# A change to a kernel

A Trainium2 kernel in Tile. Each change is traced through the code before it is run; then its result is given, and at the end why.

## The inputs

From the reference program:

~~~python
D_MODEL = 1024
BATCH = 1
SEQ = 256
DEPTH = 1
HG_HEADS = 4
HG_KDIM = 128
HG_VDIM = 128
HG_KWIDTH = HG_HEADS * HG_KDIM
HG_WIDTH = HG_HEADS * HG_VDIM
DA_HEADS = 4
DA_HEAD_DIM = 64
DA_WIDTH = DA_HEADS * 2 * DA_HEAD_DIM
MIX_WIDTH = HG_WIDTH + DA_WIDTH
IN_SIZES = (HG_KWIDTH, HG_KWIDTH, HG_WIDTH, HG_WIDTH, DA_WIDTH, DA_WIDTH, DA_WIDTH)
IN_WIDTH = sum(IN_SIZES)
D_FF = -(-8 * D_MODEL // (3 * 256)) * 256
CHUNK = 64
Q_BLOCK = 128
EPS = 1e-6
N_MOD = 6
GLA_HEADS = 4
GLA_DK = 128
GLA_DV = 256
GLA_QK = GLA_HEADS * GLA_DK
GLA_V = GLA_HEADS * GLA_DV
GLA_GATE_RANK = 16
GLA_GATE_TEMP = 16.0
RET_HEADS = 4
RET_DK = 256
RET_DV = 512
RET_QK = RET_HEADS * RET_DK
RET_V = RET_HEADS * RET_DV
ROPE_BASE = 10000.0
IN_SPLITS = (GLA_QK, GLA_QK, GLA_V, GLA_V, GLA_GATE_RANK, RET_QK, RET_QK, RET_V, RET_V, D_MODEL, D_MODEL)
D_IN = sum(IN_SPLITS)
N_GROUPS = 4
EXPERTS_PER_GROUP = 8
N_EXPERTS = N_GROUPS * EXPERTS_PER_GROUP
TOP_K_IN_GROUP = 2
EXPERT_HIDDEN = 512
def setup_inputs(seed=0):
    out = dict(first_inputs(seed))
    for name, value in second_inputs(seed + 1).items():
        if name != "x":
            out[name + "_2"] = value
    return out
def setup_inputs(seed=0):
    import zlib
    import numpy as np
    out = dict(_drawn_inputs(seed))
    spreads = {}
    factors = {'hgrn_gnorm_w': 3.169,
     'diff_lambda_k1': 5.668,
     'diff_lambda_q2': 5.68,
     'diff_subln_w': 7.13,
     'norm2_w': 5.772,
     'gla_norm_w_2': 11.398,
     'ret_norm_w_2': 11.847,
     'router_group_b_2': 9.086,
     'norm_ffn_w_2': 3.438,
     'router_expert_b_2': 8.0}
    for name, (base, spread) in spreads.items():
        noise = np.random.default_rng([zlib.crc32(name.encode()), seed]).standard_normal(out[name].shape)
        drawn = base * np.exp(spread * noise) if base else spread * noise
        out[name] = __import__('jax').numpy.asarray(drawn.astype(out[name].dtype))
    for name, factor in factors.items():
        out[name] = (out[name] * factor).astype(out[name].dtype)
    return out
~~~

## The kernel

This version passes the check below. Parts that the changes do not touch are left out, as marked.

~~~python
from contextlib import ExitStack
import concourse.bass as bass
import concourse.tile as tile
from concourse import mybir
from concourse._compat import with_exitstack
F32 = mybir.dt.float32
F32R = mybir.dt.float32r
I32 = mybir.dt.int32
AF = mybir.ActivationFunctionType
ALU = mybir.AluOpType
AX = mybir.AxisListType
PSUM = bass.MemoryType.PSUM
EPS = 1e-6
D = 1024
# ... lines 15 to 17 left out
NE = 32
NR = 4
NST = 7
# ... lines 21 to 23 left out
PIECES = ((0, 512), (512, 256), (768, 256))
# ... lines 25 to 40 left out
def _constants():
# ... lines 42 to 46 left out
    for n, m in enumerate(LEVELS):
# ... lines 48 to 53 left out
    for b, heads in enumerate(((0, 1, 2, 3), (0, 1, 2, 3))):
# ... lines 55 to 70 left out
def rows(a):
    return a.rearrange("t (p c) -> t p c", c=8)
def perm(a):
    return a.rearrange("t (c p) -> t p c", c=8)
# ... lines 75 to 83 left out
class Net:
    def __init__(self, ctx, tc, t, out, cap=64):
# ... lines 86 to 89 left out
        self.ps = ent(tc.tile_pool(name="ps", bufs=8, space=PSUM))
        self.st = ent(tc.tile_pool(name="st", bufs=NST))
    def psum(self):
        return self.ps.tile([128, 512], F32, name="acc")[:, :]
    def w4(self, dt=F32, n=1024):
        return self.p4.tile([128, n], dt, name="w4", tag="w4")[:, :]
# ... lines 96 to 103 left out
    def load(self, view, c, n):
        t = self.st.tile([128, 2048], F32, name="stage", tag="stage")
# ... lines 106 to 126 left out
    def push(self, st, shape, parts, cb=None, rot=False, now=False, low=None):
        nc = self.nc
        n = shape[0] * shape[1]
        src, pat, kw = st, "p (a b) -> p a b", dict(a=shape[0])
        if rot:
            src, pat, kw = st.rearrange("p c (e two) -> p c two e", two=2), "p (a b c) -> p a b c", dict(a=shape[0], b=2)
# ... lines 133 to 145 left out
    def step(self):
# ... lines 147 to 149 left out
        for i, part in enumerate(u.parts):
            part(u.h, u.l)
# ... lines 152 to 155 left out
        if u.cb and not u.now:
            self.late.append(u.cb)
# ... lines 158 to 162 left out
    def run_late(self):
        late, self.late = self.late, []
        for f in late:
# ... lines 166 to 184 left out
        while (self.main or self.bg) if g is None else (g is self.main or g in self.bg):
            self.pump(1 + len(self.bg))
            self.run_late()
    def part_b(self, h, l, x, c0, nk, f, o, first, last):
        nc = self.nc
        for c in range(nk):
            ws = slice(c * 256 + f * 128, c * 256 + (f + 1) * 128)
            nc.tensor.matmul(o, h[:, ws], x.h[c0 + c], start=first and c == 0, stop=False)
            nc.tensor.matmul(o, h[:, ws], x.l[c0 + c], start=False, stop=False)
            nc.tensor.matmul(o, l[:, ws], x.h[c0 + c], start=False, stop=last and c == nk - 1)
    def part_a(self, p, h, l, x, c0, j0, n, tiles=(0, 1)):
        nc = self.nc
        for j in range(j0, j0 + n):
            c = c0 + j
# ... lines 199 to 204 left out
    def proj_b(self, w, col, ncol, x, cb, rot=False, name=None, start=None):
        for u in range(ncol // 256):
            p = []
            def part(f, p=p, u=u):
                def run(h, l):
                    if start and not u + f:
                        start()
                    if not f:
                        p.append(self.psum())
                    self.part_b(h, l, x, 0, 8, f, p[0][:, f * 256:(f + 1) * 256], True, True)
                return run
            self.push(self.load_b(w, col + 256 * u), (8, 256), [part(0), part(1)],
                      lambda u=u, p=p: (cb(u, p.pop()), u + 1 == ncol // 256 and self.ready.add(name)), rot)
    def proj_a(self, w, col, x, cb, name=None):
        p = []
        def part(c0, j0):
            def run(h, l):
                if not c0 + j0:
                    p.extend([self.psum(), self.psum()])
                self.part_a(p, h, l, x, c0, j0, 2)
            return run
# ... lines 226 to 229 left out
        for c0 in (0, 4):
            self.push(self.load_a(w, c0 * 128, col), (4, 512), [part(c0, 0), part(c0, 2)], done if c0 else None, now=True)
    def rows_a(self, w, nk, x, cb, start=None, before=None, ahead=None, mid=None):
        nc = self.nc
        p = []
        def block(c, j, h, l, ts, qs):
# ... lines 236 to 238 left out
            for t in ts:
                xh, xl = x.h[c][:, t * 128:(t + 1) * 128], x.l[c][:, t * 128:(t + 1) * 128]
                s = [slice(j * 1024 + q * 512, j * 1024 + (q + 1) * 512) for q in range(2)]
# ... lines 242 to 246 left out
        for g in range(0, nk, 2):
            parts = [lambda h, l, c=g + j, j=j: block(c, j, h, l, (0, 1), (0, 1)) for j in range(2)]
            st = self.load(w[g * 128:(g + 2) * 128, :].rearrange("(c p) n -> p c n", p=128), 2, 1024)
            self.push(st, (2, 1024), parts if g + 4 < nk else [])
# ... lines 251 to 259 left out
        held, self.queue = self.queue, []
        ahead and ahead()
        for t in range(2):
            for q in range(2):
                for i, u in enumerate(held):
# ... lines 265 to 275 left out
    def square_half(self, h, junk, ss, q):
        s = slice(q * 512, (q + 1) * 512)
        self.nc.scalar.activation(junk[:, s], h[:, s], AF.Square, accum_out=ss[:, q:q + 1])
    def mean_square(self, junk, src, ss, k):
        self.nc.scalar.activation(junk, src, AF.Square, scale=D ** -0.5, accum_out=ss[:, k:k + 1])
# ... lines 281 to 289 left out
    def mean_eps(self, ss):
# ... lines 291 to 293 left out
        nc.vector.tensor_scalar(v, v, 1.0 / D, EPS, op0=ALU.mult, op1=ALU.add)
# ... lines 295 to 299 left out
    def row_rstd(self, h, junk):
        ss = self.sm(2)
        for q in range(2):
            self.square_half(h, junk, ss, q)
        return self.inv_sqrt(self.mean_eps(ss))
# ... lines 305 to 307 left out
    def norm_tr(self, ps, xn, t):
        for c in range(8):
            i = c % 2
            self.nc.tensor.transpose(ps[c // 2][:, i * 256 + t * 128:i * 256 + (t + 1) * 128],
                                     xn[:, c * 128:(c + 1) * 128], self.ident)
    def norm_cols(self, ps, x, scale, shift=None, c0=0, c1=8):
        nc = self.nc
        for c in range(c0, c1, 2):
# ... lines 316 to 330 left out
    def bcast_row(self, ap, n, dt=F32):
        return bass.AP(tensor=ap.tensor, offset=ap.offset, ap=[[0, 128], [1, n]])
    def load_rows(self, eng, rows):
        rt, r0, c0 = self.w2()[:, :128], 0, sum(r for r, _ in self.col.values())
        for name, o, r in rows:
# ... lines 336 to 341 left out
            self.col[name + str(o) if o else name] = (r, c0 + r0)
            r0 += r
        return rt, c0, r0
    def columns(self, rows):
        nc = self.nc
        rt, c0, r = rows
        p = self.psum()
        nc.tensor.transpose(p[:, :r], rt[:r, :], self.ident[:r, :r])
        nc.vector.tensor_copy(self.cols[:, c0:c0 + r], p[:, :r])
    def c(self, name, i=0, n=1):
        c0 = self.col[name][1] + i
        return self.cols[:, c0:c0 + n]
    def start(self):
# ... lines 355 to 363 left out
        self.ident = cst[:, C_ID:C_ID + 128]
# ... lines 365 to 393 left out
        ps = [self.psum() for _ in range(4)]
# ... lines 395 to 399 left out
        self.acc = [self.open_banks()]
        for i, p in enumerate(ps):
            (nc.vector.tensor_copy if i % 2 else nc.scalar.copy)(tr[i], p)
# ... lines 403 to 406 left out
        ps = [self.psum(), self.psum()]
# ... lines 408 to 410 left out
    def load_ada01(self, n):
        return [self.load_b(self.t["w_ada"][0], part * 1024 + n * 256) for part in (1, 0)]
    def mm_ada01(self, sts):
        p = self.psum()
        for k, st in enumerate(sts):
            for c in range(8):
                j = c % 4
                self.nc.tensor.matmul(p[32 * j:32 * (j + 1), k * 256:(k + 1) * 256], self.spad[:, c, :], st[:, c, :],
# ... lines 419 to 424 left out
    def fin_ada01(self, m, n):
        nc, q = self.nc, self.psum()
        self.fin_ada(q, 0, m)
        s = slice(2 * n, 2 * n + 2)
# ... lines 429 to 431 left out
    def mm_ada(self, sts):
        nc = self.nc
        p = self.psum()
        for k, st in enumerate(sts):
            for j in range(4):
                nc.tensor.matmul(p[32 * j:32 * (j + 1), :], self.spad[:, 4 * k + j, :], st[:, j, :],
# ... lines 438 to 443 left out
    def fin_ada(self, q, o, *ms):
        for n, m in enumerate(ms):
            for i in range(4):
                self.nc.tensor.matmul(q[:, o + n * 4 + i:o + n * 4 + i + 1], m[:, i * 128:(i + 1) * 128], self.ones[:, 0:1], start=True, stop=True)
    def gate_tile(self, part):
        g = self.w4b(int(part == 5))
        a = self.t["b_ada"]
        self.nc.sync.dma_start(g, bass.AP(tensor=a.tensor, offset=a.offset + part * 1024, ap=[[0, 128], [1, 1024]]))
        self.modn[part] = g
    def ada(self, part):
        nc, t = self.nc, self.t
        if part in (2, 5):
            self.gate_tile(part)
        def mm(n):
            return self.mm_ada([self.load_a(t["w_ada"][0], k * 512, part * 1024 + n * 512) for k in range(2)])
        def fin(m):
            q = self.psum()
            if part in (2, 5):
# ... lines 462 to 465 left out
        def add(n, q):
            if part in (2, 5):
                g = self.modn[part][:, n * 512:(n + 1) * 512]
                nc.vector.tensor_add(g, g, q)
            else:
                nc.vector.tensor_add(self.modc[:, part - 1, n * 4:(n + 1) * 4], q[:, :4],
                                     self.c("b_ada3072", (part - 3) * 8 + n * 4, 4))
# ... lines 473 to 486 left out
    def decay_scores(self, q, k, b, es, out):
        nc = self.nc
        f = lambda a, n: a.rearrange("p (b i) -> p b i", i=n)
        at = [self.w2() for _ in range(2)]
        out += at
        for a in at:
            nc.gpsimd.memset(a, 0.0)
# ... lines 494 to 500 stand in the diff
        def expo(d, m):
            for x, sign in zip(halves(d, m), (-es, es)):
                nc.scalar.activation(x, x, AF.Exp, scale=sign)
        def factors(d, m):
            lo, hi = halves(d, m)
            nc.vector.tensor_mul(lo, lo, f(k, 2 * m)[:, :, :m])
            nc.vector.tensor_mul(hi, hi, f(q, 2 * m)[:, :, m:])
        ds = {}
        def ahead(n):
            lv = lambda i: LEVELS[i] if 0 <= i < len(LEVELS) else 0
            if lv(n + 1):
                factors(ds[n + 1], lv(n + 1))
            if lv(n + 2):
                expo(ds[n + 2], lv(n + 2))
            if lv(n + 3):
# ... lines 516 to 522 stand in the diff
        yield
        nc.scalar.activation(gk, gk, AF.Exp, scale=-es)
        nc.vector.tensor_mul(gq, gq, q)
        ahead(-3)
        yield
        nc.vector.tensor_mul(gk, gk, k)
        sx = self.w2()
        g3 = lambda a, h, c: a[:, h * 256 + c * 64:h * 256 + (c + 1) * 64]
        for h in range(4):
            nc.vector.tensor_scalar(sx[:, h * 64:(h + 1) * 64], g3(gk, h, 0), eb[:, h * 4 + 1:h * 4 + 2], None, op0=ALU.mult)
# ... lines 533 to 538 left out
        for i in range(2):
            for h in range(4):
                nc.tensor.matmul(p2[0:64, i * 256 + h * 64:i * 256 + (h + 1) * 64], g3(gk, h, 2 * i), g3(gq, h, 2 * i + 1), start=True, stop=True)
        for h in range(4):
            for c, qs in enumerate((g3(gq, h, 2), sx[:, 256 + h * 64:256 + (h + 1) * 64])):
                for half, ks in enumerate((sx[:, h * 64:(h + 1) * 64], g3(gk, h, 1))):
                    nc.tensor.matmul(px[half * 64:(half + 1) * 64, h * 128 + c * 64:h * 128 + (c + 1) * 64], ks, qs,
                                     start=True, stop=True, tile_position=(0, 64 * half))
        del gk, gq, sx
# ... lines 548 to 557 left out
        for n, m in enumerate(LEVELS):
# ... lines 559 to 579 left out
            def done(m=m, mask=mask, ps=ps):
                for i in range(2):
                    if m:
                        o4 = at[i].rearrange("p (h b i) -> p h b i", h=4, i=2 * m)[:, :, :, m:]
                        p4 = ps[0][:, i * 256:(i + 1) * 256].rearrange("p (h b i) -> p h b i", h=4, i=m)
                        m4 = mask.rearrange("p (b i) -> p b i", i=m)[:, None, :, :].to_broadcast([128, 4, 64 // m, m])
                    else:
                        o4, p4, m4 = f(at[i], 128), f(ps[i], 128), mask[:, None, :].to_broadcast([128, 4, 128])
# ... lines 588 to 596 left out
    def apply_scores(self, at, atx, i, h, o, v):
        nc = self.nc
        s = slice(h * 128, (h + 1) * 128)
# ... lines 600 to 602 left out
    def squares(self, ps, nh):
# ... lines 604 to 606 left out
        for b, p in enumerate(ps):
# ... lines 608 to 611 left out
    def gate(self, ps, nh, r, gate):
# ... lines 613 to 616 left out
        for b, p in enumerate(ps):
            y = self.w2()
            if gate is None:
                nc.vector.tensor_mul(y.rearrange("p (h v) -> p h v", h=per), p.rearrange("p (h v) -> p h v", h=per),
                                     r[:, b * per:(b + 1) * per, None].to_broadcast([128, per, dv]))
            else:
                for h in range(per):
                    s = slice(h * dv, (h + 1) * dv)
                    nc.vector.scalar_tensor_tensor(y[:, s], p[:, s], r[:, b * per + h:b * per + h + 1], gate(b)[:, s],
# ... lines 626 to 628 left out
    def tr(self, y):
        p = self.psum()
        for j in range(y.shape[1] // 128):
            self.nc.tensor.transpose(p[:, j * 128:(j + 1) * 128], y[:, j * 128:(j + 1) * 128], self.ident)
        return p
    def to_xt(self, p, w, dst, c0, i):
# ... lines 635 to 637 left out
        hi, lo = [v(a)[:, :, i * 128:(i + 1) * 128] for a in (dst.h4[c0 // 4], dst.l4[c0 // 4])]
        if n <= 2:
            for j in range(n):
                e = slice(j, 4, n)
# ... lines 642 to 644 left out
        else:
            u = v(self.w2())
            nc.vector.tensor_mul(u, v(p), w[:, :, None].to_broadcast([128, 4, 128]))
            self.split_x(hi, lo, u)
    def first(self):
# ... lines 650 to 659 left out
        loads = [lambda i=i, m=m: nc.sync.dma_start(lv[:, i, :], t[m])
                 for i, m in enumerate(("diff_lambda_q1", "diff_lambda_q2", "diff_lambda_k1", "diff_lambda_k2"))]
        rows = self.load_rows(loads, [
            ("hgrn_lb_logits", 0, 8), ("b_ada", 3072, 16), ("norm2_w", 0, 8), ("hgrn_gnorm_w", 0, 1),
            ("diff_subln_w", 0, 1), ("norm_mix_w_2", 0, 8), ("gla_gk_bias_2", 0, 4), ("gla_norm_w_2", 0, 2),
            ("ret_norm_w_2", 0, 16), ("norm_ffn_w_2", 0, 8), ("norm_final_w_2", 0, 8)])
# ... lines 666 to 669 left out
        def vectors(rows):
            self.columns(rows)
# ... lines 672 to 700 left out
        def hgrn():
# ... lines 702 to 725 left out
            ys = [self.gate([os[i]], 4, r[i], lambda b_, i=i: g[:, i * 512:(i + 1) * 512])[0] for i in range(2)]
# ... lines 727 to 736 left out
        def attention():
            yield from self.need("aq", "ak")
            def weights(n, i, heads):
# ... lines 740 to 744 left out
                for m in range(2):
                    for j, hd in enumerate(heads):
                        r = slice(m * 64, (m + 1) * 64)
# ... lines 748 to 773 left out
            for n, (i, heads) in enumerate(groups):
# ... lines 775 to 814 left out
            for i in range(2):
                nc.vector.tensor_mul(r[i], r[i], r0[i])
                ys.append(self.gate([os[i]], 4, r[i], None)[0])
# ... lines 818 to 823 left out
        def adas():
            for part in (2, 3, 4):
                yield from self.ada(part)
                yield
        def on_f(i, p):
            s = slice(i * 512, (i + 1) * 512)
            nc.scalar.activation(f[:, s], p, AF.Sigmoid)
            for j in range(2):
                hd = 2 * i + j
                s = slice(hd * 256, (hd + 1) * 256)
# ... lines 834 to 836 left out
        acc, tr = self.acc, self.tr_x
        cols = lambda n: self.norm_cols(tr, u, lambda k_: self.a1[:, k_:k_ + 1], lambda k_: self.modc[:, 0, k_:k_ + 1], 2 * n, 2 * n + 2)
        def quarter(qr, n, st, between=None):
            col, cb, name = cbs[n]
            def part(f0):
                def run(wh, wl):
                    if f0 and between:
                        between()
                    if len(acc) <= n:
                        acc.append(self.open_banks())
                    for pairs in (((wh, u.h), (wh, u.l)), ((wl, u.h),)):
                        for f_ in (f0, f0 + 1):
                            o = acc[n][f_ // 2][:, (f_ % 2) * 256:(f_ % 2 + 1) * 256]
                            for c in range(2):
                                ws, kc = slice(c * 512 + f_ * 128, c * 512 + (f_ + 1) * 128), qr * 2 + c
                                for wt, x in pairs:
                                    nc.tensor.matmul(o, wt[:, ws], x[kc], start=False, stop=wt is wl and kc == 7 and f_ % 2 == 1)
                return run
            def done():
                for i in range(2):
                    cb(i, acc[n].pop(0))
                self.ready.add(name)
            self.push(st, (2, 512), [part(0), part(2)], done if qr == 3 else None)
        def quarter_load(qr, n):
            st = self.load(w[qr * 256:(qr + 1) * 256, cbs[n][0]:cbs[n][0] + 512].rearrange("(c p) n -> p c n", p=128), 2, 512)
            two()
            return st
        self.rates = (0,)
        vec = vectors(rows)
# ... lines 866 to 873 left out
        for qr in range(4):
            for n in range(3):
                st = quarter_load(qr, n)
# ... lines 877 to 886 left out
                quarter(qr, n, st, (lambda qr=qr: rest[qr + 1]()) if n == 2 and qr < 3 else None)
# ... lines 888 to 915 left out
        def gate_0():
            ps = []
            def part(f, low):
                def run(wh, wl):
                    if not low:
                        ps.append(self.psum()[:, :256])
                    for c in range(8):
                        ws = slice(c * 256 + f * 128, c * 256 + (f + 1) * 128)
                        for w_, x in ((wh, u2.l),) if low else ((wh, u2.h), (wl, u2.h)):
                            nc.tensor.matmul(ps[f], w_[:, ws], x[c], start=not low and not c and w_ is wh, stop=low and c == 7)
                return run
# ... lines 927 to 931 left out
            self.push(self.load_b(t["w_ffn_gate"][0], 0), (8, 256), [part(f, low) for low in (False, True) for f in range(2)], done, low=nc.gpsimd)
# ... lines 933 to 942 left out
        gate = lambda g0: self.proj_b(t["w_ffn_gate"][0], g0, 256, u2, on_g(g0))
        up = lambda g0: self.proj_b(t["w_ffn_up"][0], g0, 256, u2, on_u(g0))
        def add_gated(i, q_, p, part):
            s = slice(q_ * 512, (q_ + 1) * 512)
            y = self.w2()
            nc.vector.tensor_mul(y, p, self.modn[part][:, s])
# ... lines 949 to 954 left out
        def turn(i):
# ... lines 956 to 964 left out
            part = lambda a, b: a[b // 4].rearrange("p (c t) -> p c t", c=4)[:, :, i * 128:(i + 1) * 128]
# ... lines 966 to 974 left out
            nc.scalar.activation(part(u2.h4, 4), us[1], AF.Copy)
            for b in (0, 4):
                (nc.vector if i else nc.gpsimd).tensor_sub(part(u2.l4, b), us[b // 4], part(u2.h4, b).bitcast(F32))
        def after_mix(i, q_, p):
# ... lines 979 to 981 left out
            for k in range(n):
                o = slice(k * 512 // n, (k + 1) * 512 // n)
                s = slice(q_ * 512 + o.start, q_ * 512 + o.stop)
# ... lines 985 to 1009 left out
        for g0 in range(0, DFF, 256):
            if g0:
                gate(g0)
            up(g0)
        fw = self.w4b(0)
        nc.sync.dma_start(fw, self.bcast_row(t["final_norm_w"], D))
# ... lines 1016 to 1040 left out
        def mean_squares(i, q_):
            s = slice(q_ * 512, (q_ + 1) * 512)
# ... lines 1043 to 1049 left out
        def start():
            fwn.append(self.w4())
            nc.sync.dma_start(fwn[0], self.bcast_row(t["norm_mix_w_2"], D))
            nc.gpsimd.tensor_mul(fwn[0], fwn[0], fw)
        def after_ff(i, q_, p):
# ... lines 1055 to 1061 left out
            for k in range(n):
                o = slice(k * w, (k + 1) * w)
                s = slice(q_ * 512 + o.start, q_ * 512 + o.stop)
# ... lines 1065 to 1078 left out
            s = slice(q_ * 512, (q_ + 1) * 512)
            y = self.x1[i]
            nc.gpsimd.tensor_mul(y[:, s], h[i][:, s], fw[:, s])
# ... lines 1082 to 1088 left out
        for i in range(2):
# ... lines 1090 to 1092 left out
            nc.vector.scalar_tensor_tensor(v2[:, 1:2], v2[:, 1:2], 1.0 / D, v2[:, 0:1], op0=ALU.mult, op1=ALU.add)
# ... lines 1094 to 1096 left out
    def rope(self):
# ... lines 1098 to 1100 left out
        nc.sync.dma_start(pi_, self.bcast_row(t["positions_2"], 256))
# ... lines 1102 to 1115 left out
        for i, off in enumerate((0.25, 0.0)):
# ... lines 1117 to 1130 left out
    def lead_load(self):
        nc, w = self.nc, self.t["w_in_2"][0]
        t = self.st.tile([128, 2048], F32, name="stage", tag="stage").rearrange("p (c n) -> p c n", c=8)
        for f, col in enumerate((3072, 0)):
# ... lines 1135 to 1142 left out
    def second(self):
# ... lines 1144 to 1156 left out
        def gla():
# ... lines 1158 to 1181 left out
            for i in range(2):
# ... lines 1183 to 1191 left out
                ys = self.gate(os, 4, r, lambda b_, i=i: gg[i][:, b_ * 512:(b_ + 1) * 512])
# ... lines 1193 to 1215 left out
        def on_lead():
            dg = self.w2()[:, :256]
            for i in range(2):
                nc.vector.tensor_scalar(dg[:, i * 128:(i + 1) * 128], self.ident, r1[i], None, op0=ALU.mult)
# ... lines 1220 to 1239 left out
        def part_k(wh, wl):
            pk.append(self.psum())
            for c in range(8):
                ws = slice(c * 128, (c + 1) * 128)
                for n, (wt, x) in enumerate(((wh, u.h), (wh, u.l), (wl, u.h))):
# ... lines 1245 to 1258 left out
        nc.vector.tensor_mul(self.trig, self.trig, rb[:, None, :].to_broadcast([128, 2, 256]))
        cosb = self.trig[:, 0:1, :].to_broadcast([128, 2, 256])
        sinb = self.trig[:, 1:2, :].to_broadcast([128, 2, 256])
        for n, base in enumerate((3088, 4112)):
# ... lines 1263 to 1275 left out
        def branch_gate(m):
            def cb(i, p):
                o = m[i // 2][:, (i % 2) * 512:(i % 2 + 1) * 512]
                nc.vector.tensor_mul(o.rearrange("p (e t) -> p e t", e=2), p.rearrange("p (e t) -> p e t", e=2),
                                     rb[:, None, :].to_broadcast([128, 2, 256]))
# ... lines 1281 to 1352 left out
        for g in range(4):
            ps = []
            def part(j, f, ps=ps, g=g):
                def run(wh, wl):
                    if not g + j + f:
                        self.drain()
                    if not j + f:
                        ps.extend([self.psum(), self.psum()])
                    self.part_b(wh, wl, rt, 8 * j, 8, f, ps[f][:, :256], j == 0, j == 1)
                return run
            def done(g=g, ps=ps):
                for f in range(2):
                    c = 2 * g + f
                    s = slice((c % 4) * 256, (c % 4 + 1) * 256)
# ... lines 1367 to 1370 left out
            for j in range(2):
                self.push(self.load_b(wr[1024 * j:1024 * (j + 1), :], 256 * g), (8, 256), [part(j, 0), part(j, 1)], done if j else None)
# ... lines 1373 to 1377 left out
        nc.sync.dma_start(br[:, 0:4], self.bcast_row(t["router_group_b_2"], 4))
        nc.sync.dma_start(br[:, 4:36], self.bcast_row(t["router_expert_b_2"], 32))
        def before():
            self.wr = self.w4()[:, :512].rearrange("p (c n) -> p c n", c=8)
            nc.gpsimd.memset(self.wr[:, :, 36:], 0.0)
            nc.vector.tensor_mul(self.wr[:, :, :36], wr[:, :, :36], self.c("norm_ffn_w_2", 0, 8)[:, :, None].to_broadcast([128, 8, 36]))
            self.swap()
            self.load_ahead(NFW)
            self.fw = self.w4()
            nc.sync.dma_start(self.fw, self.bcast_row(t["norm_ffn_w_2"], D))
# ... lines 1388 to 1390 left out
        self.r3, self.uh, self.ul, self.lp = [], [None, None], [None, None], [None, None]
# ... lines 1392 to 1398 left out
        def add_h(i, q_, p):
            n = 2 if i and q_ else 1
            for k in range(n):
                o = slice(k * 512 // n, (k + 1) * 512 // n)
                s = slice(q_ * 512 + o.start, q_ * 512 + o.stop)
# ... lines 1404 to 1407 left out
            if q_:
# ... lines 1409 to 1412 left out
                self.r3.append(self.inv_sqrt(self.mean_of(ss[i], 2 + i)))
# ... lines 1414 to 1416 left out
    def tr_0(self, i):
        if i:
            self.hf = self.w4()
            self.nc.gpsimd.tensor_mul(self.hf[:, :512], self.h[1][:, :512], self.fw[:, :512])
# ... lines 1421 to 1423 left out
        self.nc.scalar.copy(self.ht[i][:, :512], p)
        yield
        self.logits(i, 0, 4)
    def tr_1(self, i):
# ... lines 1428 to 1430 left out
        self.nc.scalar.copy(self.ht[i][:, 768:], p[1][:, :256])
        yield
        self.logits(i, 4, 8)
    def logits(self, i, c0, c1):
        nc = self.nc
        if not c0:
            self.lp[i] = self.psum()
        p = self.lp[i]
        for c in range(c0, c1):
# ... lines 1440 to 1442 left out
    def choose(self, i):
        nc, V, tl = self.nc, self.nc.vector, self.tl
        rev4, rev32 = self.cst[:, C_REV:C_REV + 4], self.cst[:, C_REV + 4:C_REV + 36]
        g4 = lambda a: a.rearrange("p (g e) -> p g e", g=4)
        lg = tl(36)
        V.scalar_tensor_tensor(lg, self.lp[i][:, :36], self.r3[i], self.br, op0=ALU.mult, op1=ALU.add)
        yield
        gl, el = lg[:, :4], lg[:, 4:]
        m, nm, f, e4, pen = tl(1), tl(1), tl(1), tl(4), tl(4)
        V.tensor_reduce(m, gl, axis=AX.X, op=ALU.max)
        yield
        V.scalar_tensor_tensor(e4, gl, m, rev4, op0=ALU.is_equal, op1=ALU.mult)
        yield
        V.tensor_reduce(f, e4, axis=AX.X, op=ALU.max)
        V.tensor_scalar(nm, m, -1.0, None, op0=ALU.mult)
        gs = self.gs[i] = tl(1)
        nc.scalar.activation(tl(4), gl, AF.Exp, bias=nm, accum_out=gs)
        yield
        V.tensor_scalar(pen, e4, f, -1.0, op0=ALU.is_equal, op1=ALU.add)
        yield
        em, e1, o1, em2, e2 = tl(32), tl(32), tl(32), tl(32), tl(32)
        V.scalar_tensor_tensor(g4(em), pen[:, :, None].to_broadcast([128, 4, 8]), 1e30, g4(el), op0=ALU.mult, op1=ALU.add)
        yield
        v1, f1, v2, f2 = tl(1), tl(1), tl(1), tl(1)
        V.tensor_reduce(v1, em, axis=AX.X, op=ALU.max)
        yield
        V.scalar_tensor_tensor(e1, em, v1, rev32, op0=ALU.is_equal, op1=ALU.mult)
        yield
        V.tensor_reduce(f1, e1, axis=AX.X, op=ALU.max)
        yield
        V.tensor_scalar(o1, e1, f1, None, op0=ALU.is_equal)
        yield
        V.scalar_tensor_tensor(em2, o1, -1e30, em, op0=ALU.mult, op1=ALU.add)
        yield
        V.tensor_reduce(v2, em2, axis=AX.X, op=ALU.max)
        yield
        V.scalar_tensor_tensor(e2, em2, v2, rev32, op0=ALU.is_equal, op1=ALU.mult)
        yield
        V.tensor_reduce(f2, e2, axis=AX.X, op=ALU.max)
        yield
        V.scalar_tensor_tensor(self.M[i], e2, f2, o1, op0=ALU.is_equal, op1=ALU.add)
        self.o[i] = o1, e2, f2, v1, v2
    def place_of(self, i):
        nc, V = self.nc, self.nc.vector
        away = self.tl(32)
        V.tensor_scalar(away, self.M[i], -1000.0, 1000.0, op0=ALU.mult, op1=ALU.add)
        yield
        V.tensor_add(self.place[i], self.rank[i], away)
        if self.cap < 64:
            V.tensor_scalar(away, self.rank[i], float(self.cap), 1000.0, op0=ALU.is_ge, op1=ALU.mult)
            V.tensor_add(self.place[i], self.place[i], away)
        self.spread(self.sp[:, i, :], i, 0)
        ex, v1, v2 = self.tl(1), *self.o[i][3:]
        nc.scalar.activation(ex, v1, AF.Exp, scale=-1.0, bias=v2)
        self.ex[i] = ex
    def gates_of(self, i):
        V, tl = self.nc.vector, self.tl
        o1, e2, f2 = self.o[i][:3]
        w1, w2, o2 = tl(1), tl(1), tl(32)
        V.tensor_scalar(w1, self.ex[i], 1.0, self.gs[i], op0=ALU.add, op1=ALU.mult)
        V.tensor_scalar(o2, e2, f2, None, op0=ALU.is_equal)
        V.reciprocal(w1, w1)
        V.tensor_mul(w2, w1, self.ex[i])
        V.tensor_scalar(self.G[i], o1, w1, None, op0=ALU.mult)
        V.scalar_tensor_tensor(self.G[i], o2, w2, self.G[i], op0=ALU.mult, op1=ALU.add)
        late = self.late[:, i, :]
        V.tensor_scalar(late, self.rank[i], float(self.cap), None, op0=ALU.is_ge)
        V.tensor_mul(late, late, self.G[i])
    def ranks(self, i):
        nc = self.nc
        p, tri = self.psum(), self.cst[:, C_TRI:C_TRI + 128]
        if i:
            nc.tensor.matmul(p[:, :32], self.ones, self.M[0], start=True, stop=False)
        nc.tensor.matmul(p[:, :32], tri, self.M[i], start=not i, stop=True)
        self.rank[i] = p[:, :32]
        return p
    def route_0(self, i):
        nc, V = self.nc, self.nc.vector
        scr, used = self.w4(), [0]
        def tl(n):
            used[0] += n
# ... lines 1524 to 1530 stand in the diff
        yield next(t)
        next(t)
        V.scalar_tensor_tensor(perm(x), rows(self.h[0]), self.r3[0], rows(self.fw), op0=ALU.mult, op1=ALU.mult)
        yield
        next(t, 0)
# ... lines 1536 to 1541 stand in the diff
        for n, _ in enumerate(g):
            if n % 5 == 4:
                yield
        while not self.last:
            yield
        self.ranks(0)
        yield
# ... lines 1549 to 1552 left out
    def route_1(self, i):
        nc, V, x, hf = self.nc, self.nc.vector, self.x[1], self.hf
        nc.gpsimd.tensor_mul(hf[:, 512:], self.h[1][:, 512:], self.fw[:, 512:])
# ... lines 1556 to 1562 left out
        d0 = self.dispatch(0)
        g = self.choose(1)
        next(g), next(g)
        uh, ul = self.uh[1], self.ul[1] = self.w4(F32R), self.w4(F32R)
        next(d0)
        for q in range(2):
            k, s = slice(q * 4, (q + 1) * 4), slice(q * 512, (q + 1) * 512)
# ... lines 1570 to 1575 stand in the diff
        for _ in d0:
            pass
        for _ in self.place_of(1):
            pass
        p = self.psum()
        for i in range(2):
            nc.tensor.matmul(p[:, :32], self.ones, self.M[i], start=not i, stop=i == 1)
# ... lines 1583 to 1587 left out
        V.tensor_reduce(cnt, p[:, :32], axis=AX.X, op=ALU.max)
        V.tensor_copy(mc, cnt)
        self.maxcount = mc
    def dispatch(self, i):
        nc = self.nc
        ps = []
        for c in range(0, 8, 2):
            p = self.psum()
            for j in range(2):
                s = slice((c + j) * 128, (c + j + 1) * 128)
                nc.tensor.matmul(p[:, j * 256:(j + 1) * 256], self.uh[i][:, s], self.sp[:, i, :], start=True, stop=False)
                nc.tensor.matmul(p[:, j * 256:(j + 1) * 256], self.ul[i][:, s], self.sp[:, i, :], start=False, stop=True)
            ps.append(p)
        yield
        for c in range(0, 8, 2):
# ... lines 1603 to 1606 left out
            else:
                nc.scalar.copy(o, p)
    def spread(self, o, i, e0):
        self.nc.vector.tensor_tensor(o.rearrange("p (e s) -> p e s", e=NR),
                                     self.cst[:, C_IOTA:C_IOTA + 64][:, None, :].to_broadcast([128, NR, 64]),
                                     self.place[i][:, e0:e0 + NR, None].to_broadcast([128, NR, 64]), op=ALU.is_equal)
    def tiles_e(self):
        def columns(kind, e, c0, n, split=False):
            w = self.weights(kind, e)
            yield self.load_tile(w[0][:, :, c0:c0 + n], 4, n)
            m = 2 if split else 4
            for c in range(0, 4, m):
                yield self.load_tile(w[1][:, c:c + m, c0:c0 + n], m, n)
# ... lines 1620 to 1625 left out
        for e in range(0, NE - 4, 2):
            for kind in ("gate", "up", "down"):
                yield from whole(kind, e)
        yield from whole("gate", NE - 4)
        yield from whole("up", NE - 4)
        yield from whole("gate", NE - 2)
        yield from columns("down", NE - 4, 0, 512)
        yield from whole("up", NE - 2)
        yield from columns("down", NE - 4, 512, 512)
        for c0, n in PIECES:
            yield from columns("down", NE - 2, c0, n, c0 + n == D)
# ... lines 1637 to 1645 left out
    def slot(self):
# ... lines 1647 to 1649 left out
        return (self.st, "stage") if kind == "S" else (self.early, f"early{n}") if kind == "E" else (self.st2, f"late{n}")
# ... lines 1651 to 1663 left out
    def slots_of(self, e0):
        nc, dsp = self.nc, self.sp
        if e0:
            for i in range(2):
                self.spread(dsp[:, i, :], i, e0)
        for i in range(2):
            nc.vector.tensor_mul(self.dg[:, i, :].rearrange("p (e s) -> p e s", e=NR),
                                 dsp[:, i, :].rearrange("p (e s) -> p e s", e=NR).bitcast(F32),
                                 self.G[i][:, e0:e0 + NR, None].to_broadcast([128, NR, 64]))
    def turn_slots(self):
        nc, p = self.nc, self.psum()
        for pr in range(2):
            for i in range(2):
                nc.tensor.transpose(p[:, pr * 256 + i * 128:pr * 256 + (i + 1) * 128], self.dg[:, i, pr * 128:(pr + 1) * 128], self.ident)
# ... lines 1678 to 1681 left out
    def fetch(self):
        nc, dsp = self.nc, self.sp
        for c in range(0, 8, 2):
            p = self.psum()
            for j in range(2):
                s = slice((c + j) * 128, (c + j + 1) * 128)
                for n, (src, i) in enumerate(((self.uh, 0), (self.ul, 0), (self.uh, 1), (self.ul, 1))):
                    nc.tensor.matmul(p[:, j * 256:(j + 1) * 256], src[i][:, s], dsp[:, i, :], start=n == 0, stop=n == 3)
            (nc.scalar.copy if c % 4 else nc.vector.tensor_copy)(self.xg[c // 4][:, c % 4:c % 4 + 2, :], p.rearrange("p (c s) -> p c s", c=2))
# ... lines 1691 to 1694 left out
    def combine(self, os, pr, y, s=slice(None), start=False, stop=False):
# ... lines 1696 to 1699 left out
    def pairs(self, y):
# ... lines 1701 to 1705 left out
        before, first = None, True
# ... lines 1707 to 1712 left out
        for rd in range(NE // NR - 1):
            for pr in range(2):
                self.hidden(self.xg, pr, hid)
                add(0)
                if pr:
                    add(1)
                self.hidden_rows(hid)
                if not pr:
                    add(1)
                    g = self.turn_slots()
# ... lines 1723 to 1728 stand in the diff
                    self.down(p, hid, [lambda c, w=w: w(c)[:, q * 512:(q + 1) * 512] for w in ws])
                    self.weigh(ys[q], p, g[:, pr:pr + 1])
                before = pr
                if rd == JOIN_ROUND and pr == 0:
                    for i in range(2):
# ... lines 1734 to 1739 stand in the diff
        ps = []
        for n in range(2):
            o = self.psum()
            ws = self.pair_e(8)
            for c in range(8):
                for j in range(2):
# ... lines 1746 to 1755 left out
    def hidden_rows(self, hid):
        p = self.psum()
        h4 = hid.rearrange("s (p c) -> s c p", c=4)
        for c in range(4):
            self.nc.tensor.transpose(p[:, c * 128:(c + 1) * 128], h4[:, c, :], self.ident)
        self.nc.scalar.copy(hid, p)
# ... lines 1762 to 1766 left out
    def norm_weights(self):
        nc = self.nc
        self.fin_w, diag = self.w4(), self.w4()
        for c in range(8):
            nc.vector.tensor_scalar(diag[:, c * 128:(c + 1) * 128], self.ident, self.c("norm_final_w_2", c), None, op0=ALU.mult)
        def spread(q):
            p = self.psum()
            nc.tensor.matmul(p, self.ones, diag[:, q * 512:(q + 1) * 512], start=True, stop=True)
            nc.scalar.copy(self.fin_w[:, q * 512:(q + 1) * 512], p)
        return spread
    def part(self, y):
        nc = self.nc
        (_, _), (_, w1), (c2, w2) = PIECES
        last = self.w4()
        for i in range(2):
            nc.vector.tensor_copy(last[:, i * w2:(i + 1) * w2], y[i][1][:, w1:])
        def join():
            self.acc = [[y[i][0], y[i][1][:, :w1], self.psum()[:, :w2]] for i in range(2)]
            for i in range(2):
                nc.tensor.matmul(self.acc[i][2], self.ident, last[:, i * w2:(i + 1) * w2], start=True, stop=False, skip_group_check=True)
        return join
    def finish(self, y, last):
        nc, h = self.nc, self.h
        c2 = PIECES[2][0]
        hid = [self.gh[:, 512:], self.gh[:, :512]]
        self.hidden(self.xg, 0, hid[0])
# ... lines 1793 to 1799 stand in the diff
            self.weigh(t, p, gate[:, pr:pr + 1])
            return t
        p1, w1, y1 = {}, {}, {}
        def products(n, chunks=(0, 1, 2, 3)):
            c0, w = PIECES[n]
            if not chunks[0]:
                p1[n] = self.psum()[:, :w]
# ... lines 1807 to 1813 left out
        def combine(pr, n, t, s=slice(None)):
            self.combine([self.acc[0][n], self.acc[1][n]], pr, t, s, stop=pr == 1)
        def squares(n):
            c0, w = PIECES[n]
            s = slice(c0, c0 + w)
            for i in range(2):
                nc.scalar.activation(hid[0][:, :w], self.acc[i][n], AF.Square, scale=D ** -0.5, accum_out=ss[i][:, n:n + 1])
                if n < 2:
                    nc.vector.tensor_mul(o[i][:, s], self.acc[i][n], self.fin_w[:, s])
        def half(q):
            p = self.psum()
            self.down(p, hid[0], [lambda c, w=w: w[:, c, :] for w in [self.tile_e() for _ in range(2)]])
            t = weigh(0, p, 512)
            def add():
                for n in ((1, 2) if q else (0,)):
                    c0, w = PIECES[n]
                    combine(0, n, t, slice(c0 - q * 512, c0 - q * 512 + w))
            return add
        adds = []
# ... lines 1833 to 1840 stand in the diff
        add = half(1)
        o = [self.w4(), self.w4()]
        products(0)
        add()
        products(1)
        combine(1, 0, y1[0])
        squares(0)
# ... lines 1848 to 1855 left out
        r = []
        for i in range(2):
            v = self.sm(1)
            nc.vector.tensor_add(v, ss[i][:, 2:3], ss[i][:, 3:])
            r.append(self.inv_sqrt(v))
        for i in range(2):
            nc.scalar.activation(o[i][:, :512], o[i][:, :512], AF.Copy, scale=r[i])
# ... lines 1863 to 1883 stand in the diff
                for name, k in (("expert_w_gate_2", 8), ("expert_w_up_2", 8), ("expert_w_down_2", 4)):
                    w[name] = []
                    for half in range(2):
                        x = self.st.tile([128, 2048], F32, name="ovw", tag="stage")
                        nc.sync.dma_start(x.rearrange("p (c n) -> p c n", c=k // 2),
                                          t[name][0, bass.ds(e, 1)].rearrange("o (p c) n -> p (o c) n", c=k)[:, half * k // 2:(half + 1) * k // 2, :])
                        w[name].append(x)
                wd = w["expert_w_down_2"]
                gate = self.sm(2)
                nc.vector.tensor_copy(gate, self.late[:, :, bass.ds(e, 1)].rearrange("p i o -> p (i o)"))
                hid = self.w4().rearrange("p (f s) -> p f s", f=4)
                for f in range(4):
                    both = self.psum()
                    pg, pu = both[:, :256], both[:, 256:]
# ... lines 1898 to 1900 left out
                            nc.tensor.matmul(p, w4[:, c % 4, f, :], ut[c // 4][:, c % 4, :], start=c == 0, stop=c == 7)
                    nc.scalar.activation(hid[:, f, :], pg, AF.Silu)
                    nc.vector.tensor_mul(hid[:, f, :], hid[:, f, :], pu)
                for i in range(2):
                    for q in range(2):
                        p = self.psum()
                        for f in range(4):
# ... lines 1908 to 1919 stand in the diff
        self.h = [self.const.tile([128, 1024], F32, name=f"h{i}") for i in range(2)]
        self.queue, self.late, self.main, self.bg, self.rates, self.n = [], [], None, [], (1,), 0
        self.ready, self.nu = set(), 0
        self.ne, self.te, self.loaded = 0, self.tiles_e(), []
        engines = mybir.EngineType
        with tc.tile_pool(name="p4", bufs=11, reuse_waits="tile") as self.p4, ExitStack() as left, ExitStack() as right:
            pool = lambda stack, name, bufs, **kw: stack.enter_context(tc.tile_pool(name=name, bufs=bufs, reuse_waits="tile", **kw))
# ... lines 1927 to 1942 left out
_INS = ["x", "c", "w_ada", "b_ada", "norm1_w", "w_in", "hgrn_lb_logits", "hgrn_gnorm_w", "diff_lambda_q1",
# ... lines 1944 to 1946 left out
        "norm_ffn_w_2", "router_group_w_2", "router_group_b_2", "router_expert_w_2", "router_expert_b_2",
# ... lines 1948 to 1951 left out
def kernel(**inputs):
# ... lines 1953 to 1963 left out
    out = nc.dram_tensor("out_0_dram", (1, T, D), _mybir.dt.float32, kind="ExternalOutput").ap()
# ... lines 1965 to 1968 left out
~~~

## The check

Each version is built for the chip and then run in the instruction-level simulator with its race detector on. The run must end, and the outputs must be finite and agree with the reference within bounds. A version can fail by a data race, a semaphore race, a deadlock, NaN or inf, wrong values, a read of memory that it has not written, or a refusal by the build. The simulator fills memory that was never written with NaN and refuses most reads of bytes that still belong to an earlier tile. Tile gives a tile its slot at its first write; tiles of one tag take their slots in the order in which the code first writes them, while other ready work may be reordered; a deadlock over slots is found when the kernel is built.

## Change 1, to the kernel above

~~~diff
--- before.py
+++ after.py
@@ -494,7 +494,7 @@
         def middle(m):
             d = self.w4()
             bm = f(b, 2 * m)
-            nc.gpsimd.tensor_sub(f(d, 2 * m), bm, bm[:, :, m - 1:m].to_broadcast([128, 512 // m, 2 * m]))
+            nc.vector.tensor_sub(f(d, 2 * m), bm, bm[:, :, m - 1:m].to_broadcast([128, 512 // m, 2 * m]))
             return d
         def halves(d, m):
             return f(d, 2 * m)[:, :, :m], f(d, 2 * m)[:, :, m:]
@@ -516,7 +516,7 @@
                 ds[n + 3] = middle(lv(n + 3))
         gk, gq = self.w4(), self.w4()
         b64 = f(b, 64)
-        nc.gpsimd.tensor_sub(f(gk, 64), b64, b64[:, :, 63:64].to_broadcast([128, 16, 64]))
+        nc.vector.tensor_sub(f(gk, 64), b64, b64[:, :, 63:64].to_broadcast([128, 16, 64]))
         nc.scalar.activation(gq, b, AF.Exp, scale=es)
         eb = self.sm(16)
         nc.scalar.activation(eb, b64[:, :, 63], AF.Exp, scale=es)
@@ -1524,7 +1524,7 @@
             return scr[:, used[0] - n:used[0]]
         self.tl = tl
         self.M, self.place, self.G, self.rank = [tl(32), tl(32)], [tl(32), tl(32)], [tl(32), tl(32)], [None, None]
-        self.late = tl(64).rearrange("p (i e) -> p i e", i=2)
+        self.late, self.rx = tl(64).rearrange("p (i e) -> p i e", i=2), tl(2)
         self.gs, self.ex, self.o = [None, None], [None, None], [None, None]
         x = self.x[0]
         t = self.tr_1(0)
@@ -1536,6 +1536,7 @@
         self.uh[0], self.ul[0] = self.w4(F32R), self.w4(F32R)
         nc.scalar.activation(self.uh[0], x, AF.Copy)
         nc.gpsimd.tensor_sub(self.ul[0], x, self.uh[0].bitcast(F32))
+        nc.gpsimd.tensor_copy(self.rx[:, 0:1], self.r3[0])
         yield
         g = self.choose(0)
         next(g)
@@ -1570,6 +1571,7 @@
             for o in (uh, x):
                 nc.scalar.activation(perm(o)[:, :, k], rows(hf)[:, :, k], AF.Copy, scale=self.r3[1])
             nc.gpsimd.tensor_sub(ul[:, s], x[:, s], uh[:, s].bitcast(F32))
+        nc.gpsimd.tensor_copy(self.rx[:, 1:2], self.r3[1])
         for _ in g:
             pass
         self.ranks(1)
@@ -1723,6 +1725,8 @@
                     self.slots_of((rd + 1) * NR)
                 else:
                     self.fetch()
+                    if rd == NE // NR - 2:
+                        spread = self.norm_weights()
                 ws = self.pair_e(4)
                 for q in range(2):
                     p = self.psum()
@@ -1734,6 +1738,8 @@
                         for q in range(2):
                             nc.tensor.matmul(y[i][q], self.ident, self.h[i][:, q * 512:(q + 1) * 512], start=False, stop=False,
                                              skip_group_check=True)
+        spread(0)
+        spread(1)
         return lambda: (add(0), add(1))
     def hidden(self, xg, pr, hid, between=None):
         nc = self.nc
@@ -1793,7 +1799,7 @@
         last()
         self.hidden_rows(hid[0])
         gate = self.turn_slots()
-        join, spread = self.part(y), self.norm_weights()
+        join = self.part(y)
         ss = [self.sm(4) for _ in range(2)]
         def weigh(pr, p, n):
             t = self.w4(F32R).rearrange("p (k n) -> p k n", k=2)[:, :, :n]
@@ -1833,8 +1839,6 @@
         def between():
             adds.append(half(0))
             join()
-            for q in range(2):
-                spread(q)
         self.hidden(self.xg, 1, hid[1], between)
         adds.pop()()
         self.hidden_rows(hid[1])
@@ -1863,21 +1867,24 @@
             nc.vector.scalar_tensor_tensor(o[i][:, c2:], self.acc[i][2], r[i], self.fin_w[:, c2:], op0=ALU.mult, op1=ALU.mult)
             nc.vector.tensor_scalar(o[i][:, 512:c2], o[i][:, 512:c2], r[i], None, op0=ALU.mult)
             nc.sync.dma_start(self.out[0, i * 128:(i + 1) * 128, :], o[i])
+        both = self.st.tile([128, 2048], F32, name="sums", tag="stage")
+        self.sums = [both[:, :D], both[:, D:]]
         for n, (c0, w) in enumerate(PIECES):
             for i in range(2):
-                (nc.vector.tensor_copy if i else nc.scalar.copy)(h[i][:, c0:c0 + w], self.acc[i][n])
+                (nc.vector.tensor_copy if i else nc.scalar.copy)(self.sums[i][:, c0:c0 + w], self.acc[i][n])
     def overflow(self):
-        nc, t, tc, h = self.nc, self.t, self.tc, self.h
+        nc, t, tc, h, y = self.nc, self.t, self.tc, self.h, self.sums
         n = nc.values_load(self.maxcount[0:1, 0:1], min_val=0, max_val=256)
         with tc.If(n > self.cap):
             ut = [self.w4().rearrange("p (c s) -> p c s", c=4) for _ in range(2)]
-            x = self.w4()
+            x, fw = [self.w4(), self.w4()], self.w4()
+            nc.sync.dma_start(fw, self.bcast_row(t["norm_ffn_w_2"], D))
+            for i in range(2):
+                nc.vector.scalar_tensor_tensor(perm(x[i]), rows(h[i]), self.rx[:, i:i + 1], rows(fw), op0=ALU.mult, op1=ALU.mult)
             for c in range(8):
                 p = self.psum()
                 for i in range(2):
-                    s, o = slice(c * 128, (c + 1) * 128), slice(i * 512 + c % 4 * 128, i * 512 + (c % 4 + 1) * 128)
-                    nc.vector.tensor_add(x[:, o], self.uh[i][:, s].bitcast(F32), self.ul[i][:, s].bitcast(F32))
-                    nc.tensor.transpose(p[:, i * 128:(i + 1) * 128], x[:, o], self.ident)
+                    nc.tensor.transpose(p[:, i * 128:(i + 1) * 128], x[i][:, c * 128:(c + 1) * 128], self.ident)
                 nc.vector.tensor_copy(ut[c // 4][:, c % 4, :], p[:, :256])
             with tc.For_i(0, NE, 1) as e:
                 w = {}
@@ -1908,12 +1915,12 @@
                             nc.tensor.matmul(p, hid[:, f, i * 128:(i + 1) * 128], wd[f // 2][:, (f % 2) * 1024 + q * 512:(f % 2) * 1024 + (q + 1) * 512],
                                              start=f == 0, stop=f == 3)
                         s = slice(q * 512, (q + 1) * 512)
-                        nc.vector.scalar_tensor_tensor(h[i][:, s], p, gate[:, i:i + 1], h[i][:, s], op0=ALU.mult, op1=ALU.add)
+                        nc.vector.scalar_tensor_tensor(y[i][:, s], p, gate[:, i:i + 1], y[i][:, s], op0=ALU.mult, op1=ALU.add)
         with tc.If(n > self.cap):
             for i in range(2):
                 o = self.w4()
-                r = self.row_rstd(h[i], o)
-                nc.vector.scalar_tensor_tensor(o, h[i], r, self.fin_w, op0=ALU.mult, op1=ALU.mult)
+                r = self.row_rstd(y[i], o)
+                nc.vector.scalar_tensor_tensor(o, y[i], r, self.fin_w, op0=ALU.mult, op1=ALU.mult)
                 nc.sync.dma_start(self.out[0, i * 128:(i + 1) * 128, :], o)
     def run(self):
         tc = self.tc
~~~

### Trace

1. The hunks, in order.
- `middle`: the `tensor_sub` into `d` (tag "w4") from `b` moves from GpSimd to VectorE.
- `gk`: the same move for `f(gk, 64)`.
- `route_0`: `self.rx = tl(2)`, two more columns of `scr` (tag "w4").
- `route_0` and `route_1`: GpSimd copies of `self.r3[0]` and `self.r3[1]` into `rx[:, 0:1]` and `rx[:, 1:2]`.
- `pairs`: `norm_weights()` is called in round 6 after `fetch()`; it takes `fin_w` and `diag` (tag "w4", pool `p4`, `bufs=11`).
- `pairs` end: `spread(0)`, `spread(1)`, one PSUM tile each (pool `ps`, 8 banks).
- `finish`: the call to `norm_weights` and the spreads in `between` go.
- `finish` end: `both`, [128, 2048] fp32 of tag "stage" (`NST = 7`), receives `self.acc` in place of `h`.
- `overflow`: `x[0]`, `x[1]`, `fw` are rebuilt from `h`, `rx` and `norm_ffn_w_2`; sums accumulate into `self.sums`.

2. The VectorE subtractions. Do the shapes or operands become illegal? `d` is [128, 1024]; `f(d, 2m)` is [128, 1024/(2m), 2m] = [128, 512/m, 2m], the broadcast shape. For `gk`, 1024/64 = 16 blocks, matching [128, 16, 64]. Both inputs are views of `b` from partition 0. The Trainium skill, "VectorE: DVE Perf Modes", ties the two-instruction hang to two SBUF inputs starting in different quadrants; here both start in quadrant 0. The same page warns that a same-engine read after write is unsafe without a wait. The chain `d` (VectorE), `expo` (ScalarE), `factors` (VectorE) goes through tiles, and Tile orders it. The arithmetic is one fp32 subtraction on either engine.

3. Room in `scr`. It holds 1024 columns. Fixed part: M, place, G at 64 each = 192, `late` 64, `rx` 2, total 258. One `choose`: 36 + (1+1+1+4+4) + 1 + 4 + 160 + 4 = 216. One `place_of`: 32 + 1 = 33. One `gates_of`: 34. Two of each: 566. The printed calls sum to 824; lines 1583 to 1587 may add a column or two. 824 is well below 1024.

4. Writers of `rx`. `rx[:, 0:1]` is written in `route_0` after `self.r3[0]` has already been read by the `scalar_tensor_tensor` on `perm(x)`. `rx[:, 1:2]` follows the activations with `scale=self.r3[1]`. So both sources exist at those points. `choose` uses `self.r3[i]` beside a PSUM input as a pointer scalar; is `r3` itself in PSUM, which GpSimd cannot touch? `inv_sqrt` is left out. It is fed by `mean_of` of `sm` tiles, and the result outlives many PSUM rotations, which points to SBUF. The GpSimd neighbours are `tensor_sub` into `ul`, other bytes. The copy maps partition to the same partition, so no Q7 core reads another core's output. Both columns are written unconditionally before `overflow`.

5. `norm_weights` in `pairs`. The loop is `range(NE // NR - 1)` = 0..6, and `NE // NR - 2` = 6, the last trip. The call sits in the `else` arm, `pr == 1`, so it runs once and `spread` is bound before the two calls after the loop. Trips 0 and 3 skip it. Its inputs, `self.ident` and `self.c("norm_final_w_2", c)`, date from `first`. `diag` takes its slot in round 6 at its eight `tensor_scalar` writes and is released after `spread(1)`. `fin_w` takes its slot at the `scalar.copy` of `spread(0)`.

6. Slot pressure on "w4". Before the change, `uh[0]`, `ul[0]`, `uh[1]`, `ul[1]` stayed live through `overflow`. Now their last reader is the `fetch()` of round 6, and `norm_weights` is called on the next line. Four slots come free before `diag` and `fin_w` ask for two. Does something written earlier wait on something written later? `diag` depends only on constants and `fetch` precedes it in the code, so no cycle forms. In `overflow` the live set is `ut` (2), `x` (2), `fw`, `scr`, `fin_w`, then `hid`, then `o`. That is at most 8 inside the first block against the former `ut` (2), `x`, four `uh`/`ul`, `scr`, `fin_w`, `hid` = 10. The count falls.

7. PSUM at the spreads. The four accumulators `y[i][q]` hold four banks. The down products of the last `pr` are drained by `weigh` into `ys`, which the deferred `add` lambda reads; `add` is left out. `g` from `turn_slots` is last read by that `weigh`. Each spread takes one bank and returns it at its `scalar.copy`, which needs only a "w4" slot (step 6). The matmul is `start=True, stop=True` over 512 columns of its own tile, so it clears no bits of an open group in another bank. The removed spreads in `between` carried waits for `diag` and `fin_w`; `squares` and the final scaling still read `fin_w` through the tile.

8. `both`. It is 8 KiB per partition, the size of every "stage" tile, so the pool does not grow. PIECES cover 0..512, 512..768, 768..1024 for i = 0 and 1: all 2048 columns are written before any read. Sources are PSUM read by ScalarE (i = 0) and VectorE (i = 1), different tiles and so different banks. At the end of `finish` the generator `tiles_e` has yielded its last pieces, and `products` has consumed them, so a slot is free.

9. "stage" in the `For_i` body. The body allocates 3 names × 2 halves = 6 tiles. With `both` live through the second `If`, 6 + 1 = 7 = `NST`. Is that one too many? It fits exactly, and all six can be live together. An eighth holder from the expert stream would exceed it. `slot` and `load_tile` are left out; the printed generator ends at the last `down` piece. Trip 0, trip 15 and trip 31 allocate the same six, each released by its matmuls in the same trip.

10. Values in `overflow`. `perm(x[i]) = rows(h[i]) * rx * rows(fw)` is the expression `route_0` uses for `self.x[0]`, with views [128, 128, 8] and the same broadcast row of `norm_ffn_w_2`. It needs `h` to be the residual before the experts. The copies that overwrote `h` at the end of `finish` now go to `sums`, and the join matmul only reads `h`. No printed line between routing and `overflow` writes `h`. The transposes take `x[i][:, c*128:(c+1)*128]`: c = 0 gives columns 0..128, c = 7 gives 896..1024, as `uh[i][:, s]` did. The `fw` DMA is fp32 to fp32 from the sync queue, no cast. Every later use of the sums, including `row_rstd(y[i], o)`, reads `y`, which holds what `h` held before.

11. Weighing. No step reached a failure. The tightest resource is the "stage" count of exactly 7, possible trouble only through lines left out. The riskiest new access is the read of `rows(h[i])` and `self.rx` in `overflow`; it is closed by the redirection of the `acc` copies to `self.sums[i][:, c0:c0 + w]` and by the two `tensor_copy` lines into `rx`. The forecast is a pass, with a slot deadlock at build as the residual risk.

Verdict before the run: it passes the check (chance of passing: 80 in 100).

### Result

The version passed the check. It also gave the right result on a Trainium2 chip.

## Why change 1 passed

A near version deadlocked:

~~~text
DeadlockException: Deadlock detected!
Tile acc_9255 (needed by I-9228, BassTileLoopBlock from kernel.py::1886) is waiting for a slot of tag 'acc' (without tag= or offset=, a tile's tag is its name) of pool 'ps' (bufs=8); only 6 of that tag's slots are held (by acc_7184, acc_7185, acc_7186, acc_7187, acc_9010, acc_9011), but this control-flow block can't start until as many are free as its body uses.
If the tiles on a line above must be live at the same time, raise bufs= for their tag or give some of them another tag.
  line 1969, in kernel: with _tile.TileContext(nc) as tc:
~~~

From that version to this one (the hunks that bear on the fault; 4 others are left out):

~~~diff
--- before.py
+++ after.py
@@ -1867,6 +1868,11 @@
             nc.vector.tensor_scalar(o[i][:, 512:c2], o[i][:, 512:c2], r[i], None, op0=ALU.mult)
             nc.sync.dma_start(self.out[0, i * 128:(i + 1) * 128, :], o[i])
+        both = self.st.tile([128, 2048], F32, name="sums", tag="stage")
+        self.sums = [both[:, :D], both[:, D:]]
+        for n, (c0, w) in enumerate(PIECES):
+            for i in range(2):
+                (nc.vector.tensor_copy if i else nc.scalar.copy)(self.sums[i][:, c0:c0 + w], self.acc[i][n])
     def overflow(self):
-        nc, t, tc, h = self.nc, self.t, self.tc, self.h
+        nc, t, tc, h, y = self.nc, self.t, self.tc, self.h, self.sums
         n = nc.values_load(self.maxcount[0:1, 0:1], min_val=0, max_val=256)
         with tc.If(n > self.cap):
@@ -1876,7 +1882,4 @@
             for i in range(2):
                 nc.vector.scalar_tensor_tensor(perm(x[i]), rows(h[i]), self.rx[:, i:i + 1], rows(fw), op0=ALU.mult, op1=ALU.mult)
-            for n, (c0, w) in enumerate(PIECES):
-                for i in range(2):
-                    (nc.vector.tensor_copy if i else nc.scalar.copy)(h[i][:, c0:c0 + w], self.acc[i][n])
             for c in range(8):
                 p = self.psum()
~~~

The change needs `h` intact in `overflow`, so the copies of `self.acc` could no longer land in `h` at the end of `finish`. Where they go decides the case.

The rule comes from the message: a control-flow block "can't start until as many are free as its body uses".

The near version made the copies `(h[i][:, c0:c0 + w], self.acc[i][n])` inside `with tc.If(n > self.cap):`. `self.acc` is 2 × 3 = 6 tiles of tag 'acc', and the message lists 6 held: likely the four `y[i][q]` (acc_7184 to acc_7187) and the two from `join` (acc_9010, acc_9011). That leaves 8 − 6 = 2 slots for the loop block I-9228, the `tc.For_i(0, NE, 1)`, whose body takes four `both` and four `p` tiles per trip. The six were still held after their copies, likely until the `If` ends.

This version copies into `self.sums[i][:, c0:c0 + w]` in `finish`, before the `If`, so the six banks are released first. The original kernel was protected by the same placement.

The price is `both`, one of `NST = 7` "stage" slots. The loop body takes 3 × 2 = 6, and 6 are free. The near version stopped at the build; whether the passing run took the `n > self.cap` branch is not shown.

The trace in hindsight. Step 5 dates `self.ident` from `first`, while the line that sets it stands in `start`; nothing hangs on that. Step 9 decided most: 6 + 1 = 7 "stage" slots, which the build accepted. Step 3's 258 + 566 = 824 and step 6's 8 against 10 recount correctly. The trace missed the risk that the near version exposes: it counted no 'acc' slots at the `For_i`, and steps 8, 10 and 11 valued the copies into `self.sums` only for coverage and for sparing `h`. Step 4 guessed SBUF for `r3`; steps 6, 7, 8 and 9 rested on left-out lines. The result settles the placement of `r3` and the slot doubts. Step 10's values in `overflow` stay unconfirmed: no run shows that branch taken.

To carry over. When a change moves the last reader of PSUM accumulators, or adds a tile that stays live across `tc.If` or `tc.For_i`, count for each tag the slots still held at the block's entry against `bufs` and what the body takes. Treat a tile that is written outside an `If` and read inside it as held there.
